# A change to a kernel

A Trainium2 kernel in Tile. Each change is traced through the code before it is run; then its result is given, and at the end why.

## The inputs

From the reference program:

~~~python
D_MODEL = 1024
BATCH = 1
SEQ = 1024
DEPTH = 2
DEC_BATCH = 8
DEC_SEQ = 1
PAST_LEN = 2048
PAGE_SIZE = 128
HEAD_DIM = 64
DILATED_GROUPS = ((128, 1), (512, 4), (2048, 16))
N_DIL = len(DILATED_GROUPS)
HEADS_PER_GROUP = 4
ATT_QKV = N_DIL * HEADS_PER_GROUP * HEAD_DIM
ATT_OUT = HEADS_PER_GROUP * HEAD_DIM
CONV_DIM = D_MODEL - ATT_OUT
CONV_WIDTH = 31
D_IN = 3 * ATT_QKV + 2 * CONV_DIM
D_FF = 4 * D_MODEL
ROT_DIM = HEAD_DIM // 4
ROPE_THETA = 500000.0
BLK = 128
ATT_SCALE = HEAD_DIM ** -0.5
RMS_EPS = 1e-6
LN_EPS = 1e-5
NEG_INF = -1e30
kernel_name = "hybrid_dilated_attn_conformer_decoder_step"
_drawn_inputs = setup_inputs
def setup_inputs(seed: int = 0) -> dict:
    key = jax.random.key(seed)
    ks = jax.random.split(key, 20)
    f32 = jnp.float32
    def nrm(k, shape, scale):
        return jax.random.normal(k, shape, f32) * scale
    def kv_shape(w):
        return (DEPTH, DEC_BATCH, 2, min(w, PAST_LEN), HEADS_PER_GROUP, HEAD_DIM)
    return {
        "x_prompt": nrm(ks[0], (BATCH, SEQ, D_MODEL), 1.0),
        "x_sample": nrm(ks[1], (DEC_BATCH, DEC_SEQ, D_MODEL), 1.0),
        "cache_kv_w128": nrm(ks[2], kv_shape(DILATED_GROUPS[0][0]), 1.0),
        "cache_kv_w512": nrm(ks[3], kv_shape(DILATED_GROUPS[1][0]), 1.0),
        "cache_kv_w2048": nrm(ks[4], kv_shape(DILATED_GROUPS[2][0]), 1.0),
        "state_conv": nrm(ks[5], (DEPTH, DEC_BATCH, CONV_WIDTH - 1, CONV_DIM), 0.5),
        "w_in": nrm(ks[6], (DEPTH, D_MODEL, D_IN), D_MODEL ** -0.5),
        "w_o": nrm(ks[7], (DEPTH, D_MODEL, D_MODEL), D_MODEL ** -0.5),
        "conv_w": nrm(ks[8], (DEPTH, CONV_WIDTH, CONV_DIM), CONV_WIDTH ** -0.5),
        "conv_b": nrm(ks[9], (DEPTH, CONV_DIM), 0.02),
        "conv_ln_g": 1.0 + nrm(ks[10], (DEPTH, CONV_DIM), 0.02),
        "conv_ln_b": nrm(ks[11], (DEPTH, CONV_DIM), 0.02),
        "norm_mix": 1.0 + nrm(ks[12], (DEPTH, D_MODEL), 0.02),
        "norm_ffn": 1.0 + nrm(ks[13], (DEPTH, D_MODEL), 0.02),
        "w_up": nrm(ks[14], (DEPTH, D_MODEL, D_FF), D_MODEL ** -0.5),
        "w_down": nrm(ks[15], (DEPTH, D_FF, D_MODEL), D_FF ** -0.5),
        "norm_final": 1.0 + nrm(ks[16], (D_MODEL,), 0.02),
    }
def setup_inputs(seed=0):
    import zlib
    import numpy as np
    out = dict(_drawn_inputs(seed))
    spreads = {}
    factors = {'conv_ln_g': 3.756, 'conv_ln_b': 4.519, 'norm_final': 8.102, 'norm_ffn': 4.282}
    for name, (base, spread) in spreads.items():
        noise = np.random.default_rng([zlib.crc32(name.encode()), seed]).standard_normal(out[name].shape)
        drawn = base * np.exp(spread * noise) if base else spread * noise
        out[name] = jnp.asarray(drawn.astype(out[name].dtype))
    for name, factor in factors.items():
        out[name] = (out[name] * factor).astype(out[name].dtype)
    return out
~~~

## The kernel

This version passes the check below. Parts that the changes do not touch are left out, as marked.

~~~python
from contextlib import ExitStack, contextmanager, nullcontext
import concourse.bass as bass
import concourse.tile as tile
from concourse import mybir
from concourse._compat import with_exitstack
F32 = mybir.dt.float32
F32R = mybir.dt.float32r
AF = mybir.ActivationFunctionType
ALU = mybir.AluOpType
AX = mybir.AxisListType
PSUM = bass.MemoryType.PSUM
DRAM = bass.MemoryType.DRAM
P = 128
D = 1024
KD = D // P
SEQ = 1024
NB = 8
TOK = SEQ + NB
# ... lines 19 to 21 left out
CD = 768
NCT = CD // P
# ... lines 24 to 27 left out
BANKS = {'mm': 2, 'sc': 2, 'tr': 2, 'pv': 1, 'ln': 1}
# ... lines 29 to 38 left out
TH = TOK // 2
TQ = TH // 2
# ... lines 41 to 48 left out
SCORES_LATER = 600
# ... lines 50 to 79 left out
):
    nc = tc.nc
    const = ctx.enter_context(tc.tile_pool(name="const", bufs=1))
    wp = ctx.enter_context(tc.tile_pool(name="wp", bufs=1))
    xs = ctx.enter_context(tc.tile_pool(name="xs", bufs=1))
    tp = ctx.enter_context(tc.tile_pool(name="tp", bufs=1))
    dp = ctx.enter_context(tc.tile_pool(name="dp", bufs=1, space=DRAM))
    state = {"piece": 0, "next": 0, "bank": 0, "norm": 1, "lent": []}
    def open_banks(name):
        state["scope"] = ExitStack()
        state["ps"] = state["scope"].enter_context(tc.tile_pool(name=name, bufs=1, space=PSUM, reuse_waits="tile"))
# ... lines 91 to 96 left out
    def bank(tag, name):
        return state["ps"].tile([P, 512], F32, tag=tag, name=name, bufs=BANKS[tag])
# ... lines 99 to 108 left out
    def ps_s(name):
        return state["ps"].tile([P, 2, 256], F32, tag="sc", name=name, bufs=2)
    def ps_t(name):
        return state["ps"].tile([P, 4, P], F32, tag="tr", name=name, bufs=2)
    def ps_o(name):
        return state["ps"].tile([P, 4, P], F32, tag="pv", name=name, bufs=1)
# ... lines 115 to 133 left out
    def later(off):
        tc.cur_priority += off
        yield
        tc.cur_priority -= off
# ... lines 138 to 143 left out
        raw = pool.tile([P, 2, 256], F32, tag=tag, name=f"raw{i}", bufs=bufs)
# ... lines 145 to 171 left out
    for l in range(DEPTH):
        for b in range(NB):
            for kv in range(2):
                for g, (win, _) in enumerate(GROUPS):
                    n = (win - 1) * 256
                    src = caches[g][l, b, kv].rearrange("t h d -> (t h d)")
                    dst = kvs[g][l, b, kv].rearrange("t h d -> (t h d)")
# ... lines 179 to 186 left out
    class InOrder:
        def __init__(self):
            self.last = None
        def __call__(self, emit):
            with tc.issue_after(self.last.ins) if self.last else nullcontext():
# ... lines 192 to 195 left out
    def big(name, dt=F32):
        return tp.tile([P, TOK], dt, tag="big", name=name, bufs=3)
    def act(k, name):
        return tp.tile([P, TOK], F32, tag="act", name=name, bufs=NCT) if k < NCT else big(name)
    def spare(name):
        return tp.tile([P, TOK], F32, tag="out", name=name, bufs=2)
    def norm_split(xk, gcol, nm, by_chunks=False):
        xh, xl, acc = [], [], None
        for k in range(KD):
            x = xk(k)
            h = xs.tile([P, TOK], F32R, tag="xh", name=f"xh{nm}_{k}", bufs=8)
            lo = xs.tile([P, TOK], F32R, tag="xl", name=f"xl{nm}_{k}", bufs=8)
            for a, b in ((0, CHUNKS[1][0]), (CHUNKS[1][0], TOK)) if k == 0 and by_chunks else ((0, TOK),):
                nc.scalar.activation(h[:, a:b], x[:, a:b], AF.Copy, scale=gcol(k))
                nc.vector.scalar_tensor_tensor(lo[:, a:b], x[:, a:b], gcol(k), h[:, a:b].bitcast(F32), op0=ALU.mult, op1=ALU.subtract)
            xh.append(h)
            xl.append(lo)
            if acc is None:
                acc = tp.tile([P, TOK], F32, tag="acc", name=f"acc{nm}", bufs=1)
            with later(NORM_LATER):
                if k == 0:
                    nc.scalar.activation(acc, x, AF.Square)
                else:
                    sq = spare(f"sq{nm}_{k}")
# ... lines 220 to 223 left out
    def newton(y, v, t):
        nc.vector.scalar_tensor_tensor(t, y, -0.5, y, op0=ALU.mult, op1=ALU.mult)
        nc.vector.tensor_tensor(t, t, v, op=ALU.mult)
        nc.vector.scalar_tensor_tensor(y, t, 1.5, y, op0=ALU.add, op1=ALU.mult)
    def rstd_from(acc, n, eps, nm, tmp, rounds, bank_of=ps_x, more=()):
# ... lines 229 to 231 left out
        for chunks in rounds:
            p = bank_of(f"rs{nm}{chunks[0][0]}")
            at, m = [], 0
            for lo, w in chunks:
# ... lines 236 to 240 left out
                at.append(m)
# ... lines 242 to 244 left out
            nc.vector.tensor_scalar(v, p[:, :m], 1.0 / n, eps, op0=ALU.mult, op1=ALU.add)
            nc.scalar.activation(y, p[:, :m], AF.Abs_reciprocal_sqrt, scale=1.0 / n, bias=eps_of[eps])
            newton(y, v, t)
            for (lo, w), a in zip(chunks, at):
# ... lines 249 to 252 left out
                nc.scalar.activation(acc[:, lo:lo + w], b[:, :w], AF.Copy)
    def quarter_sums(p, sq, first=True, last=True):
        m = TH // 4
        for q in range(4):
            state["sum"] = nc.tensor.matmul(p[32 * q:32 * q + 32, 0:m], ones[:, 0:32], sq[:, m * q:m * q + m], start=first, stop=last,
                                            tile_position=(0, 32 * q), skip_group_check=True)
    def rstd_sums(acc, a, nm, p, more=()):
# ... lines 260 to 263 left out
    def power(p, nm):
        m = TH // 4
        r = big(f"rh{nm}")
        v, y, t = (r[:, 130 * j:130 * j + m] for j in range(3))
        nc.vector.tensor_scalar(v, p[:, :m], 1.0 / D, 1e-6, op0=ALU.mult, op1=ALU.add)
# ... lines 269 to 271 left out
    def rstd_spread(y, acc, a, bank_of):
        m = TH // 4
        for c in range(2):
            b = bank_of(f"rbh{a}{c}")
            for q in range(2):
                state["sum"] = nc.tensor.matmul(b[:, m * q:m * q + m], spread[:, 2 * c + q, :], y, start=True, stop=True)
            nc.scalar.activation(acc[:, a + TQ * c:a + TQ * c + TQ], b[:, :TQ], AF.Copy)
# ... lines 279 to 284 left out
    def layer(l, x_dram, xin, last):
        nm = f"L{l}"
        xh, xl, rstd, norm_rest = xin
        with ExitStack() as pa:
# ... lines 289 to 291 left out
            def columns():
                rd = dp.tile([TOK], F32, tag="rd", name=f"rd{nm}", bufs=1)
# ... lines 294 to 306 left out
            with tc.issue_after(state["load"].ins):
# ... lines 308 to 310 left out
            c_t = [None] * NCT
# ... lines 312 to 318 left out
            def utmp(name):
                return ap_.tile([P, CW - 1 + SEQ], F32, tag="u", name=name, bufs=2)[:, 0:TOK]
            def fir(l, j, u, c):
                hw = SEQ // 2
                bx = ap_.tile([P, 2, hw + 16], F32, tag="bx", name=f"bx{nm}_{j}", bufs=1)
                b, xs_ = bx[:, 0], bx[:, 1]
                nc.vector.tensor_tensor(xs_[:, 0:hw + 15], u[:, 0:SEQ + 30:2], u[:, 1:SEQ + 30:2], op=ALU.add)
                nc.gpsimd.memset(b[:, 0:1], 0.0)
# ... lines 327 to 339 stand in the diff
                return bx
            def glu(j, pieces):
                gt = big(f"gt{nm}_{j}")
                u = ap_.tile([P, CW - 1 + SEQ], F32, tag="u", name=f"u{nm}_{j}", bufs=2)
                us = ap_.tile([P, NB, CW], F32, tag="us", name=f"us{nm}_{j}", bufs=1)
                nc.sync.dma_start(us[:, :, 0:CW - 1], stateT[l, j])
                nc.gpsimd.memset(u[:, 0:CW - 1], 0.0)
                for f, chunks in ((1, QUARTERS[2:]), (0, QUARTERS[2:]), (1, QUARTERS[:2]), (0, QUARTERS[:2])) if norm_rest and j == 0 \
# ... lines 348 to 351 left out
                    for lo, w in chunks:
                        ps.append(ps_mm(f"glu{nm}_{j}{f}{lo}"))
# ... lines 354 to 357 left out
                    for (lo, w), p in zip(chunks, ps):
                        if f == 1:
                            with later(-min(GATE_SOON, tc.cur_priority)):
                                nc.vector.tensor_tensor(gt[:, lo:lo + w], p[:, :w], rstd[:, lo:lo + w], op=ALU.mult)
                        else:
                            wr = min(w, SEQ - lo)
                            nc.vector.scalar_tensor_tensor(u[:, CW - 1 + lo:CW - 1 + lo + wr], p[:, :wr], 0.5, rstd[:, lo:lo + wr],
                                                           op0=ALU.mult, op1=ALU.mult)
                            if w > wr:
                                nc.vector.scalar_tensor_tensor(us[:, :, CW - 1], p[:, wr:w], 0.5, rstd[:, SEQ:],
                                                               op0=ALU.mult, op1=ALU.mult)
                    if f == 1 and chunks[0][0] == 0:
                        nc.scalar.activation(gt, gt, AF.Tanh, scale=0.5)
                nc.vector.scalar_tensor_tensor(u[:, CW - 1:], gt[:, 0:SEQ], 1.0, u[:, CW - 1:], op0=ALU.add, op1=ALU.mult)
                nc.vector.scalar_tensor_tensor(us[:, :, CW - 1], gt[:, SEQ:], 1.0, us[:, :, CW - 1], op0=ALU.add, op1=ALU.mult)
# ... lines 373 to 376 left out
                with later(CONV_LATER):
                    bx = fir(l, j, u, c)
                    tmp = bx.rearrange("p a b -> p (a b)")[:, 0:NB * CW].rearrange("p (b t) -> p b t", b=NB)
                    nc.vector.tensor_tensor(tmp, us, cwt[:, l, j, :].unsqueeze(1).to_broadcast([P, NB, CW]), op=ALU.mult)
                    nc.vector.tensor_reduce(c[:, SEQ:], tmp, axis=AX.X, op=ALU.add)
                    nc.vector.tensor_scalar(c[:, SEQ:], c[:, SEQ:], prow(l, "cb", j), None, op0=ALU.add)
            def proj(pieces, g, f, name):
                z = big(name)
                for lo, w in QCHUNKS:
# ... lines 386 to 388 left out
                    if g == 0:
                        nc.scalar.activation(z[:, lo:lo + wr], p[:, :wr], AF.Copy)
                    elif g == 1:
                        nc.scalar.activation(z[:, 0:SEQ].rearrange("p (q i) -> p q i", q=4)[:, :, lo // 4:(lo + wr) // 4],
                                             by_group(p[:, :wr], 1), AF.Copy)
                    else:
                        nc.scalar.activation(z[:, 0:SEQ].rearrange("p (r c) -> p r c", r=16)[:, :, lo // 16:(lo + wr) // 16],
                                             by_group(p[:, :wr], 2), AF.Copy)
                    if w > wr:
                        nc.scalar.activation(z[:, SEQ:], p[:, wr:w], AF.Copy)
                return z
            def sample_rows(zz, g, o):
# ... lines 401 to 404 left out
                nc.scalar.activation(z, t[:NB, 0:2, :].rearrange("p a b -> p (a b)"), AF.Copy, scale=rcs)
                return z
            def kv_out(g, n, kv, h0, nh, src):
                o = kvp[g][l, kv, :, h0:h0 + nh, :].rearrange("t h d -> t (h d)")
                if g == 0:
                    if n == 7:
                        nc.scalar.dma_start(o, src)
                elif g == 1:
                    if n % 2 == 1:
                        nc.scalar.dma_start(o.rearrange("(i q) d -> q i d", q=4)[n // 2], src)
                else:
                    nc.scalar.dma_start(o.rearrange("(c r) d -> r c d", r=16)[2 * n:2 * n + 2], src)
            def v_unit(g, pieces):
                zz = [proj(pieces, g, f, f"zv{nm}_{g}{f}") for f in range(2)]
                vt[g] = []
                for n0 in range(0, 8, 2):
# ... lines 421 to 424 left out
                    for i in range(2):
                        n = n0 + i
                        v = ap_.tile([P, 256], F32, tag="v", name=f"v{nm}_{g}{n}", bufs=VB)
                        nc.scalar.activation(v, t[:, i, :], AF.Copy, scale=rc[:, g, n:n + 1])
                        kv_out(g, n, 1, 0, 4, v)
                        vt[g].append(v)
# ... lines 431 to 434 left out
            def rotary(z, cos, sin, tmp):
                two = lambda a: a.rearrange("p n m (s e) -> p n m s e", s=2)
                nc.vector.tensor_tensor(two(tmp), two(z)[:, :, :, ::-1], two(sin), op=ALU.mult)
                nc.vector.tensor_tensor(z, z, cos, op=ALU.mult)
                nc.vector.tensor_tensor(z, z, tmp, op=ALU.add)
            def spread_q(p, zq):
                for b0 in range(0, NB, 4):
# ... lines 442 to 444 left out
                    nc.vector.tensor_tensor(dq, ident[:NB, b0:b0 + 4].unsqueeze(2).to_broadcast([NB, 4, P]),
                                            zq.unsqueeze(1).to_broadcast([NB, 4, P]), op=ALU.mult)
                    qb = ps_x(f"qb{nm}_{p}{b0}")
                    nc.tensor.matmul(qb, ones[:NB, :], dq.rearrange("b c d -> b (c d)"), start=True, stop=True)
                    nc.vector.tensor_tensor(kc, kc, qb.rearrange("p (b d) -> p b d", b=4), op=ALU.mult)
# ... lines 450 to 452 left out
            def qk_unit(g, p, pieces):
# ... lines 454 to 468 left out
                nc.vector.tensor_tensor(prod, z[:, 0:P], z[:, P:256], op=ALU.mult)
# ... lines 470 to 473 left out
                for half in range(2):
                    tq, tk = ps_t(f"tq{nm}_{g}{p}{half}"), ps_t(f"tk{nm}_{g}{p}{half}")
                    for two in range(2):
# ... lines 477 to 483 left out
                        for i in range(2):
                            nc.scalar.activation(st[:, i, :], t[:, i, :], AF.Copy, scale=rc[:, g, n0 + i:n0 + i + 1])
# ... lines 486 to 494 left out
                    nc.scalar.activation(q, tq, AF.Copy, scale=-ASCALE)
                    nc.scalar.activation(kT[:, 4 * half:4 * half + 4, :], tk, AF.Copy)
                    qT.append(q)
                return qT, kT
            def attend(g, p, qT, kT):
                if g not in stat:
                    stat[g] = ap_.tile([P, 8, 8], F32, tag="stat", name=f"stat{nm}_{g}", bufs=2)
                o_t = spare(f"O{nm}_{g}{p}")
                O = o_t[:, 0:SEQ]
                for half in range(2):
                    po = ps_o(f"po{nm}_{g}{p}{half}")
                    for n0 in range(4 * half, 4 * half + 4, 2):
                        tiles = []
                        sh = [ps_s(f"s{nm}_{g}{p}{n0}{h}") for h in range(2)]
                        for i in range(2):
                            n = n0 + i
                            blocks = (n - 1, n) if (g == 0 and n > 0) or (g == 1 and n % 2 == 1) else (n,)
                            tiles.append((n, blocks, P * len(blocks)))
# ... lines 513 to 517 left out
                        for i, (n, blocks, w) in enumerate(tiles):
                            sm = ap_.tile([P, 2, 256], F32, tag="sm", name=f"sm{nm}_{g}{p}{n}", bufs=2)
                            sms.append(sm)
# ... lines 521 to 528 left out
                        for sm, (n, blocks, w) in zip(sms, tiles):
# ... lines 530 to 535 left out
                            nc.scalar.activation(pT[:, :2 * nbk, :], pt[:, :2 * nbk, :], AF.Copy)
# ... lines 537 to 542 left out
                    if g == 0:
                        nc.scalar.activation(O[:, 512 * half:512 * half + 512], po.rearrange("p n t -> p (n t)"), AF.Copy)
                    elif g == 1:
                        nc.scalar.activation(O.rearrange("p (b i q) -> p q b i", b=2, q=4)[:, 2 * half:2 * half + 2],
                                             po.rearrange("p (q b) i -> p q b i", q=2), AF.Copy)
                    else:
                        nc.scalar.activation(by_group(O, 2)[:, 8 * half:8 * half + 8],
                                             po.rearrange("p n (r c) -> p (n r) c", r=2), AF.Copy)
# ... lines 551 to 563 left out
                        else:
                            nc.gpsimd.dma_start(sd.rearrange("(c r) s -> r c s", r=16)[2 * n:2 * n + 2], stat[g][:, n, :])
                    nc.gpsimd.dma_start(mst[:, g - 1], sd.rearrange("(n p) s -> p n s", p=P))
            def sample_scores(g):
                dil = GROUPS[g][1]
                for b in range(0, NB, 2):
                    kc = ap_.tile([P, 2, 256], F32, tag="kvc", name=f"kc{nm}_{g}{b}", bufs=2)
                    qb = ap_.tile([P, 2, 256], F32, tag="kvc", name=f"qb{nm}_{g}{b}", bufs=2)
# ... lines 572 to 578 stand in the diff
            mst = ap_.tile([P, 2, 8, 8], F32, tag="mst", name=f"mst{nm}")
            def sample_softmax():
                pt = ps_t(f"sT{nm}")
                for g in range(3):
                    nc.tensor.transpose(pt[:32, g, :], srow[:, g, :], ident)
                sT = ap_.tile([32, 3, P], F32, tag="sm", name=f"sTs{nm}", bufs=2)
                nc.vector.tensor_copy(sT, pt[:32, 0:3, :])
                pn = ps_t(f"pm{nm}")
                nc.tensor.matmul(pn[:32, 0, 0:12], sel_t, snew.rearrange("p h g -> p (h g)"), start=True, stop=True)
                dg = ap_.tile([32, 3, 4], F32, tag="dg", name=f"dm{nm}")
                nc.vector.tensor_tensor(dg, pn[:32, 0, 0:12].rearrange("p (h g) -> p g h", g=3),
                                        sel[:, NB:].unsqueeze(1).to_broadcast([32, 3, 4]), op=ALU.mult)
# ... lines 591 to 595 left out
                nc.vector.tensor_scalar(sm[:, 2:3], sm[:, 0:1], sm[:, 1:2], -ASCALE, op0=ALU.max, op1=ALU.mult)
# ... lines 597 to 600 left out
                nc.vector.tensor_scalar(sT, sT, sm[:, 6:7], None, op0=ALU.mult)
                nc.vector.tensor_scalar(sn, sn, sm[:, 6:7], None, op0=ALU.mult)
# ... lines 603 to 608 left out
                nc.vector.tensor_tensor(dg, sn.unsqueeze(1).to_broadcast([32, 4, 3]),
                                        sel[:, NB:].unsqueeze(2).to_broadcast([32, 4, 3]), op=ALU.mult)
# ... lines 611 to 615 left out
            def sample_values(pk_s, pn_s):
                vacc = []
                for g in range(3):
                    for i in range(2):
# ... lines 620 to 622 left out
                        else:
                            vc = utmp(f"vc{nm}_{g}{i}")[:, 0:SEQ].rearrange("p (b h d) -> p b h d", b=4, h=4)
                            vacc.append(vc)
# ... lines 626 to 628 left out
                        nc.vector.tensor_tensor(v3, v3, pk_s[:, g, 16 * i:16 * i + 16].unsqueeze(2).to_broadcast([P, 16, HD]),
                                                op=ALU.mult)
# ... lines 631 to 633 left out
                for g in range(3):
                    vn = ap_.tile([NB, 4, HD], F32, tag="kvc", name=f"vnew{nm}_{g}", bufs=2)
                    nc.gpsimd.dma_start(vn.rearrange("p h d -> p (h d)"), vdram[g])
                    nc.vector.tensor_tensor(vn, vn, pn_s[:, :, g:g + 1].to_broadcast([NB, 4, HD]), op=ALU.mult)
# ... lines 638 to 650 left out
            def merge(p):
# ... lines 652 to 659 left out
                for g in range(3):
                    nc.vector.tensor_tensor(ww[:, g], top[g], mx, op=ALU.subtract)
                nc.scalar.activation(ww, ww, AF.Exp, scale=-1.0)
                nc.vector.tensor_tensor(dn, ww[:, 0], den[0], op=ALU.mult)
                for g in (1, 2):
                    nc.vector.tensor_tensor(t, ww[:, g], den[g], op=ALU.mult)
                    nc.vector.tensor_tensor(dn, dn, t, op=ALU.add)
                nc.vector.reciprocal(dn, dn)
                for g in range(3):
                    nc.vector.tensor_tensor(ww[:, g], ww[:, g], dn, op=ALU.mult)
                for g in (0, 2, 1):
# ... lines 671 to 675 left out
                    for half in range(2):
# ... lines 677 to 679 left out
                        nc.scalar.activation(wb, ww[:, g, 4 * half:4 * half + 4, :].unsqueeze(3).to_broadcast([P, 4, 2, HD]),
                                             AF.Copy)
                        for i in range(4):
                            nc.tensor.transpose(pw[:, i, :], wb[:, i].rearrange("p h d -> p (h d)"), ident)
                        nc.vector.tensor_tensor(O[:, cs], O[:, cs], pw.rearrange("p a b -> p (a b)"), op=ALU.mult)
                        if g > 0:
                            nc.vector.tensor_tensor(att[p][:, cs], att[p][:, cs], O[:, cs], op=ALU.add)
            def conv_norm():
                acc = tp.tile([P, TOK], F32, tag="acc", name=f"lnacc{nm}", bufs=1)
                nc.vector.tensor_tensor(acc, c_t[0], c_t[1], op=ALU.add)
                for j in range(2, NCT):
                    nc.vector.tensor_tensor(acc, acc, c_t[j], op=ALU.add)
                for lo, w in CHUNKS:
                    p = ps_x(f"mu{nm}_{lo}")
                    nc.tensor.matmul(p[:, :w], ones, acc[:, lo:lo + w], start=True, stop=True)
                    nc.vector.tensor_scalar(acc[:, lo:lo + w], p[:, :w], 1.0 / CD, None, op0=ALU.mult)
                for j in range(NCT):
                    nc.vector.tensor_tensor(c_t[j], c_t[j], acc, op=ALU.subtract)
                for j in range(NCT):
# ... lines 699 to 705 left out
                for j in range(NCT):
                    nc.vector.tensor_tensor(c_t[j], c_t[j], acc, op=ALU.mult)
                    nc.scalar.activation(c_t[j], c_t[j], AF.Silu, scale=prow(l, "lg", j), bias=prow(l, "lb", j))
            state["lent"] = ["mm", "mm", "sc", "sc", "pv", "tr"]
            ready = {}
            for what, *at in STEPS:
                if what in ("g", "v", "qk"):
                    pieces = [early.pop(0) if early else next_piece() for _ in range(4)]
# ... lines 714 to 737 left out
            def cat_split(k, src, halves):
                h = xs.tile([P, TOK], F32R, tag="xh", name=f"ch{nm}_{k}", bufs=8)
                lo = xs.tile([P, TOK], F32R, tag="xl", name=f"cl{nm}_{k}", bufs=8)
                if halves:
# ... lines 742 to 746 left out
                    nc.vector.tensor_tensor(lo[:, SEQ:], src[:, SEQ:], h[:, SEQ:].bitcast(F32), op=ALU.subtract)
                else:
                    nc.scalar.activation(h, src, AF.Copy)
                    nc.vector.tensor_tensor(lo, src, h.bitcast(F32), op=ALU.subtract)
                ch[k], cl[k] = h, lo
            x = []
            def x_again():
                t = act(len(x), f"x{nm}_{len(x)}")
                nc.scalar.dma_start(t, x_dram(len(x)))
                x.append(t)
            for j in range(NCT):
# ... lines 758 to 780 left out
        state["scope"].close()
        with ExitStack() as pb:
# ... lines 783 to 787 left out
            def parts_of(op, name):
                out = []
                for i in range(2):
                    if op in ("t3", "b11", "t2", "t1", "b12"):
                        hl = [xs.tile([P, TOK], F32R, tag=t, name=f"{op}{t}{name}{i}", bufs=8) for t in ("xh", "xl")]
                    else:
                        hl = [bp.tile([P, TOK], F32R, tag=t, name=f"{op}{t}{name}{i}", bufs=6) for t in ("oh", "ol")]
                    out.append(tuple(t.rearrange("p (k t) -> p k t", k=2) for t in hl))
                return out
            def held(ids):
                h, lo = (bp.tile([P, TOK], F32R, tag=t, name=f"{t}w{ids[0]}", bufs=6) for t in ("oh", "ol"))
                out = []
                for j, i in enumerate(ids):
                    raw = load_piece(i, wp, "raw", RAW)
                    hv, lv = (t[:, 512 * j:512 * j + 512].rearrange("p (a b) -> p a b", a=2) for t in (h, lo))
                    nc.scalar.activation(hv, raw, AF.Copy)
                    nc.vector.tensor_tensor(lv, raw, hv.bitcast(F32), op=ALU.subtract)
                    out.append((hv, lv))
                return out
            def block(out, f, pieces, parts, first, last):
                for q in range(2):
                    for k, (h, lo_t) in enumerate(parts):
                        wh, wl = (t[:, k % 2, P * f:P * f + P] for t in pieces[k // 2])
                        h, lo_t = (t[:, TQ * q:TQ * q + TQ] for t in (h, lo_t))
                        o = out[:, q, 0:TQ]
                        nc.tensor.matmul(o, wh, h, start=first and k == 0, stop=False, skip_group_check=True)
                        nc.tensor.matmul(o, wh, lo_t, start=False, stop=False, skip_group_check=True)
                        state["mm"] = nc.tensor.matmul(o, wl, h, start=False, stop=last and k == len(parts) - 1, skip_group_check=True)
            i0 = state["next"]
            with later(-min(PIECE_SOON, tc.cur_priority)):
                last_un = [piece_at(i) for i in (i0, i0 + 1, i0 + 2)]
                last_att, first_att = piece_at(i0 + 6), piece_at(i0 + 3)
            with later(-min(GROUP_SOON, tc.cur_priority)):
                w_att = [first_att, *held((i0 + 4, i0 + 5)), last_att]
                w0 = {"a11": held((base, base + 1)), "a21": held((base + 4, base + 5))}
            acc = tp.tile([P, TOK], F32, tag="acc", name=f"accf{nm}", bufs=1)
            class Norm:
                def __init__(self, a):
                    self.a, self.sq, self.n = a, [], 0
                def take(self, k):
# ... lines 828 to 834 left out
                    sq = spare(f"sqf{nm}{k}{self.a}")[:, 0:TH]
                    nc.scalar.activation(sq, xk, AF.Square)
                    if self.n > KD - 2 and not self.a:
                        self.sq.append(sq)
# ... lines 839 to 843 left out
                def spread(self):
                    b, m = pair("pa" if self.a else "pb", f"rbf{nm}{self.a}"), TH // 4
                    for q in range(4):
                        state["sum"] = nc.tensor.matmul(b[:, q // 2, m * (q % 2):m * (q % 2) + m], spread[:, q, :], self.y, start=True,
                                                        stop=True, skip_group_check=True)
                    nc.scalar.activation(acc[:, self.a:self.a + TH].rearrange("p (q n) -> p q n", q=2), b[:, :, 0:TQ], AF.Copy)
                def scale(self, ks):
                    for k in ks:
                        xk = x[k][:, self.a:self.a + TH]
                        mm = nc.vector.scalar_tensor_tensor(xk, xk, prow(l, "ffn", k), acc[:, self.a:self.a + TH], op0=ALU.mult, op1=ALU.mult)
# ... lines 854 to 857 left out
            def add_to(k, a, p):
                xo = x[k][:, a:a + TH].rearrange("p (q n) -> p q n", q=2)
                with later(-min(LAST_SOON, tc.cur_priority)):
                    return nc.vector.tensor_tensor(xo, xo, p[:, :, 0:TQ], op=ALU.add)
            def projection(t, beside=(), scaling=()):
# ... lines 863 to 876 left out
                        beside[f]()
                for f in range(2):
                    block(out[f], f, w_att[3:], cat(range(2), a), False, True)
                    take(6 + f, out[f])
                for un in range(3):
                    for f in range(2):
                        p = pair(("pb", "pa", "pb")[un], f"wa{nm}{t}{un}{f}")
# ... lines 884 to 898 stand in the diff
            projection(0)
            nc.scalar.activation(first_table, x[0][:, 0:1], AF.Abs_reciprocal_sqrt)
            scales = [lambda k=k: norms[0].scale((k,)) for k in range(KD)]
            projection(1, (norms[0].sums, norms[0].spread),
                       (*scales[4:], *splits("b21", b21), *scales[:4], *splits("b11", b11)))
            with later(-min(GROUP_SOON, tc.cur_priority)):
                w0 |= {"a12": [piece_at(base + 2), piece_at(base + 3)], "a22": [piece_at(base + 6), piece_at(base + 7)]}
            c0 = {}
            def first_chunk(t, beside={}):
                names = ("f11", "f21") if t == 0 else ("f12", "f22")
                out = {}
                o = ("b21", "b11") if t == 0 else ("b22", "b12")
                steps = [(names[i % 2], blk, o[i // 2], f) for i, blk in enumerate(("a12", "a22", "a11", "a21")) for f in range(2)]
                if t == 0:
                    steps = [steps[i] for i in (0, 1, 2, 4, 5, 3, 6, 7)]
                for n, blk, op, f in steps:
                    first = (n, f) not in out
                    if first:
                        out[n, f] = pair("pa" if n[1:2] == "1" else "pb", f"{n}u{nm}{f}")
                    parts = [(h[:, k, :], lo_t[:, k, :]) for h, lo_t in ops[op] for k in range(2)]
                    with tc.issue_after(state["mm"].ins) if t == 0 else nullcontext():
                        block(out[n, f], f, w0[blk], parts, first, not first)
                    if (n, blk, f) in beside:
                        beside[n, blk, f]()
                    if not first:
                        if f == 0:
                            c0[n] = (tp.tile([P, TOK], F32, tag="acc", name=f"f21{nm}_0", bufs=1) if n == "f21" else
# ... lines 926 to 932 stand in the diff
                with tc.issue_after(state["mm"].ins):
                    emit()
                state["mm"] = state["sum"]
            first_chunk(0, {("f11", "a11", 0): lambda: tied(norms[1].sums), ("f11", "a11", 1): lambda: tied(norms[1].spread)})
            order = InOrder()
            scales = [lambda k=k: norms[1].scale((k,)) for k in range(KD)]
            for emit in (*scales[4:], *splits("b22", b22), *scales[:4], *splits("b12", b12)):
                order(emit)
            first_chunk(1)
            o = ops["t2"] = parts_of("t2", f"U{nm}")
            ops["t1"] = None
            for i in range(4):
                nc.vector.tensor_tensor(b11(i), b12(i), b11(i), op=ALU.subtract)
            for i in range(2):
                t2 = big(f"t2{nm}_{i}").rearrange("p (k t) -> p k t", k=2)
                for j in range(2):
                    nc.vector.tensor_tensor(t2[:, j, :], b22(2 * i + j), b11(2 * i + j), op=ALU.subtract)
                nc.scalar.activation(o[i][0], t2, AF.Copy)
                nc.vector.tensor_tensor(o[i][1], t2, o[i][0].bitcast(F32), op=ALU.subtract)
                for j in range(2):
                    nc.vector.tensor_tensor(b21(2 * i + j), b21(2 * i + j), t2[:, j, :], op=ALU.subtract)
# ... lines 954 to 961 stand in the diff
                    raw[blk] = [load_piece(idx(blk, i), *((wp, "raw", RAW) if blk == "a12" else (bp, "rawb", 7))) for i in range(2)]
# ... lines 963 to 969 stand in the diff
                    elif step == "s4" and order is LAST:
                        todo = []
                    else:
                        return
                    if (step == "s4") == (order is LAST):
                        todo.append(("s4", "a12", "s2", ALU.subtract))
                    for o, a, b, op in todo:
# ... lines 977 to 979 left out
                with later(-min(GROUP_SOON, tc.cur_priority)):
                    for blk in ("a12", "a11", "a21", "a22"):
                        load(blk)
                for blk, op in order:
                    with later(-min(SUMS_SOON if early and blk == "s2" else GROUP_SOON, tc.cur_priority)):
                        sums(blk)
                    with later(-min(GROUP_SOON, tc.cur_priority)):
# ... lines 987 to 989 left out
                    tag, first, last = {"a12": ("d", True, True), "a11": ("a", True, False), "s2": ("a", False, False),
# ... lines 991 to 993 left out
                    for q, f in ((0, 0), (0, 1), (1, 0), (1, 1)) if by_quarters else ((0, 0), (1, 0), (0, 1), (1, 1)):
# ... lines 995 to 999 left out
                        with tc.issue_after(beside["last"][-1].ins) if beside.get("last") else nullcontext():
                            for k in range(4):
                                wh, wl = (t[:, k % 2, P * f:P * f + P] for t in w[k // 2])
                                h, lo_t = (t[:, k % 2, TQ * q:TQ * q + TQ] for t in ops[op][k // 2])
                                o = out[:, q, 0:TQ]
# ... lines 1005 to 1009 left out
                        if by_quarters:
                            with later(-LAST_SOON):
                                beside["ending"](lambda: drain(blk, f, q, out[:, q, 0:TQ]))
                            if (blk, q, f) in beside:
                                beside[blk, q, f]()
                        elif q == 1:
                            with later(-LAST_SOON if order is LAST else 0):
                                drain(blk, f, None, out[:, :, 0:TQ])
# ... lines 1018 to 1020 left out
            fd = [dp.tile([7, P, TOK], F32, tag=f"fd{g}", name=f"fd{nm}_{g}", bufs=1) for g in range(NG)]
            at = {op: i for i, (_, op) in enumerate(PRODUCTS)}
            two = lambda t: t.rearrange("p (f q n) -> p f q n", f=2, q=2)
            def fold(g, c):
                t = {n: big(f"{n}f{nm}_{g}") for n in ("t3", "t2", "t4")}
                t["t1"], t["b11"], t["b21"], t["b22"] = c["f12"], c["f11"], c["f21"], c["f22"]
                for o, a, b in (("t3", "b22", "t1"), ("t1", "t1", "b11"), ("t2", "b22", "t1"), ("t4", "b21", "t2")):
                    nc.vector.tensor_tensor(t[o], t[a], t[b], op=ALU.subtract)
# ... lines 1029 to 1031 left out
            for g in range(1, NG):
                c = {}
                def drain(step, f, _, p, g=g, c=c):
                    def room(n):
                        if f == 0:
                            c[n] = tp.tile([P, TOK], F32, tag="act", name=f"{n}{nm}_{g}", bufs=NCT)
                        return two(c[n])[:, f]
                    def square(n):
                        if f == 1:
                            nc.vector.scalar_tensor_tensor(c[n], c[n], 0.0, c[n], op0=ALU.max, op1=ALU.mult)
# ... lines 1042 to 1045 left out
                    if step == "a12":
                        nc.scalar.activation(room("f11"), p, AF.Copy)
                    elif step == "a11":
                        add("f11")
                    elif step == "s2":
                        nc.scalar.activation(room("f12"), p, AF.Copy)
                    elif step == "s1":
                        nc.scalar.activation(room("f22"), p, AF.Copy)
                    elif step == "s3":
                        add("f22")
                    elif step == "s4":
                        add("f12")
                    else:
                        nc.scalar.activation(room("f21"), p, AF.Relu)
                        if f == 1:
                            nc.scalar.activation(c["f21"], c["f21"], AF.Square)
                group(f"U{nm}_{g}", lambda blk, i, g=g: base + 16 * g + {"a11": 0, "a12": 2, "a21": 4, "a22": 6}[blk] + i, drain, early=g == 1)
                fold(g, c)
            y = []
            for k in range(KD):
                t = act(k, f"y{nm}_{k}")
                nc.scalar.dma_start(t, x_scr[:, k, :])
                y.append(t)
            for c in range(NG // 2):
                ops.clear()
                for _, op in PRODUCTS:
                    o = ops[op] = parts_of(op, f"D{nm}_{c}")
                    for i in range(2):
                        h, lo_t = o[i]
                        nc.gpsimd.dma_start(lo_t.rearrange("p k t -> p (k t)").bitcast(F32), fd[2 * c + i][at[op]])
                        if op not in ("b22", "t4"):
                            nc.scalar.activation(h, lo_t.bitcast(F32), AF.Copy)
                            nc.vector.tensor_tensor(lo_t, lo_t.bitcast(F32), h.bitcast(F32), op=ALU.subtract)
                def last_operands():
                    for op in ("b22", "t4"):
                        for h, lo_t in ops[op]:
                            nc.scalar.activation(h, lo_t.bitcast(F32), AF.Copy)
                            with tc.issue_after(state["lo"].ins):
                                nc.vector.tensor_tensor(lo_t, lo_t.bitcast(F32), h.bitcast(F32), op=ALU.subtract)
                for u in range(2):
                    def drain(step, f, q, p, u=u):
# ... lines 1087 to 1091 left out
                        for m, t in {"a12": ((0, 0),), "a11": ((0, 0),), "s2": ((0, 1),), "s1": ((1, 1),), "s3": ((1, 1),),
# ... lines 1093 to 1095 left out
                    group(f"D{nm}_{c}{u}", lambda blk, i, c=c, u=u: base + 16 * (2 * c + i) + 8 + 4 * u
                          + {"a11": 0, "a12": 1, "a21": 2, "a22": 3}[blk], drain,
                          *((LAST, last.steps(y, pair)) if c == NG // 2 - 1 and u == 1 else
                            (PRODUCTS, {("s1",): last_operands} if u == 0 else {})))
            state["next"] = base + 16 * NG
        if l < DEPTH - 1:
            open_banks(f"ps{l + 1}")
    early = []
# ... lines 1104 to 1114 left out
    class Last:
        def __init__(self, l):
            self.l = l
        def steps(self, y, pair):
# ... lines 1119 to 1246 left out
    for l in range(DEPTH):
        src = (lambda k: xT[:, k, :]) if l == 0 else (lambda k: x_scr[:, k, :])
# ... lines 1249 to 1253 left out
def _constants(np):
# ... lines 1255 to 1263 left out
    t2 = 16 * (i % 64)[:, None] + 2 * n[None, :] + (i // 64)[:, None]
# ... lines 1265 to 1273 left out
    return masks, rope, np.ascontiguousarray(rope_s), np.eye(P, dtype=np.float32), sel, np.ascontiguousarray(sel[:, 0:NB].T)
# ... lines 1275 to 1308 left out
def _build(arrays):
# ... lines 1310 to 1312 left out
    ins = [nc.dram_tensor(f"in_{i}_dram", a.shape, mybir.dt.from_np(a.dtype), kind="ExternalInput").ap()
# ... lines 1314 to 1335 left out
~~~

## The check

Each version is built for the chip and then run in the instruction-level simulator with its race detector on. The run must end, and the outputs must be finite and agree with the reference within bounds. A version can fail by a data race, a semaphore race, a deadlock, NaN or inf, wrong values, a read of memory that it has not written, or a refusal by the build. The simulator fills memory that was never written with NaN and refuses most reads of bytes that still belong to an earlier tile. Tile gives a tile its slot at its first write; tiles of one tag take their slots in the order in which the code first writes them, while other ready work may be reordered; a deadlock over slots is found when the kernel is built. The race detector takes semaphore waits and drains, with what follows from them, as order. Queue order serves between TensorE's matmuls and transposes, except in the row-tile case below; on another engine it does not order a compute instruction's write after an earlier compute instruction's read, whatever the distance. It also counts as data races, when nothing orders them, two engines on one PSUM bank and 32-partition quadrant, reads included; two matmuls from different row tiles of one tiling mode into one bank and quadrant; and two Pool instructions in which different Q7 cores both read or both write the same 16 partitions, the cores being counted from each operand's start partition. A wait on an engine's compute instruction covers its earlier compute instructions. Most reads of SBUF or PSUM bytes last written under another tensor's name are refused, padding included.

## Change 1, to the kernel above

~~~diff
--- before.py
+++ after.py
@@ -327,13 +327,14 @@
                 runs = ((c[:, 0:hw], 16, lambda m: u[:, 30 - 2 * m:30 - 2 * m + SEQ:2], lambda m: cwt[:, l, j, 30 - 2 * m:31 - 2 * m]),
                         (b[:, 1:hw + 1], 15, lambda m: u[:, 31 - 2 * m:30 - 2 * m + SEQ:2], lambda m: cwt[:, l, j, 29 - 2 * m:30 - 2 * m]),
                         (c[:, hw:SEQ], 16, lambda m: xs_[:, 15 - m:15 - m + hw], lambda m: hsum[:, l, j, m:m + 1]))
+                steps = state["steps"] = []
                 for (dst, taps, src, tap), bs in zip(runs, (prow(l, "cb", j), None, cb2[:, l, j:j + 1])):
                     if bs is None:
                         nc.scalar.activation(dst, src(0), AF.Copy, scale=tap(0))
                     else:
                         nc.scalar.activation(dst, src(0), AF.Identity, scale=tap(0), bias=bs)
                     for m in range(1, taps):
-                        nc.vector.scalar_tensor_tensor(dst, src(m), tap(m), dst, op0=ALU.mult, op1=ALU.add)
+                        steps.append(nc.vector.scalar_tensor_tensor(dst, src(m), tap(m), dst, op0=ALU.mult, op1=ALU.add))
                 nc.vector.tensor_tensor(c[:, hw:SEQ], c[:, hw:SEQ], c[:, 0:hw], op=ALU.subtract)
                 nc.vector.tensor_tensor(c[:, hw:SEQ], c[:, hw:SEQ], b[:, 1:hw + 1], op=ALU.subtract)
                 nc.vector.tensor_tensor(c[:, 0:hw], c[:, 0:hw], b[:, 0:hw], op=ALU.add)
@@ -572,7 +573,7 @@
                     nc.sync.dma_start(kc, caches[g][l, b:b + 2, 0].rearrange("b (i s) h d -> i s b (h d)", s=dil)[:, 0])
                     nc.gpsimd.dma_start(qb.rearrange("p b d -> p (b d)"),
                                         qdram[g][b:b + 2, :].rearrange("b d -> (b d)").unsqueeze(0).to_broadcast([P, 512]))
-                    with later(SCORES_LATER):
+                    with later(SCORES_LATER), tc.issue_after(state["steps"][5 + 6 * b].ins):
                         nc.vector.tensor_tensor(kc, kc, qb, op=ALU.mult)
                         nc.vector.tensor_reduce(srow[:, g, 4 * b:4 * b + 8], kc.rearrange("p b (h d) -> p (b h) d", d=HD),
                                                 axis=AX.X, op=ALU.add)
@@ -884,15 +885,16 @@
                         block(p, f, w_att[un:un + 1], cat(range(2), a), True, True)
                         take(2 * un + f, p)
             ops = {}
-            def splits(op, src):
+            def splits(op, src, behind=None):
                 o = ops[op] = parts_of(op, f"U{nm}")
                 def split(i):
                     h, lo_t = (t[:, i % 2, :] for t in o[i // 2])
-                    nc.scalar.activation(h, src(i), AF.Copy)
+                    with tc.issue_after(behind.ins) if behind else nullcontext():
+                        nc.scalar.activation(h, src(i), AF.Copy)
                     return nc.vector.tensor_tensor(lo_t, src(i), h.bitcast(F32), op=ALU.subtract)
                 return [lambda i=i: split(i) for i in range(4)]
-            def split_tokens(op, src):
-                for split in splits(op, src):
+            def split_tokens(op, src, behind=None):
+                for split in splits(op, src, behind):
                     split()
             b11, b12 = (lambda i: x[i][:, 0:TH]), (lambda i: x[i][:, TH:])
             b21, b22 = (lambda i: x[4 + i][:, 0:TH]), (lambda i: x[4 + i][:, TH:])
@@ -926,7 +928,7 @@
                                      spare(f"f11{nm}_0") if n == "f11" else
                                      tp.tile([P, TOK], F32, tag="act", name=f"{n}{nm}_0", bufs=NCT))
                         o = c0[n].rearrange("p (f q n) -> p f q n", f=2, q=2)[:, f]
-                        nc.scalar.activation(o, out[n, f][:, :, 0:TQ], AF.Relu)
+                        state["read"] = nc.scalar.activation(o, out[n, f][:, :, 0:TQ], AF.Relu)
                         if f:
                             nc.scalar.activation(c0[n], c0[n], AF.Square)
             def tied(emit):
@@ -954,8 +956,8 @@
             split_tokens("t1", b11)
             for i in range(4):
                 nc.vector.tensor_tensor(b12(i), b22(i), b12(i), op=ALU.subtract)
-            split_tokens("t3", b12)
-            split_tokens("t4", b21)
+            split_tokens("t3", b12, state["read"])
+            split_tokens("t4", b21, state["read"])
             def group(name, idx, drain, order=PRODUCTS, beside={}, early=False):
                 raw, w = {}, {}
                 def load(blk):
@@ -963,7 +965,7 @@
                 def sums(step):
                     if step == "s2":
                         for n in ("s1", "s2"):
-                            t = tp.tile([P, TOK], F32, tag="act", name=f"{n}{name}", bufs=NCT) if early else spare(f"{n}{name}")
+                            t = big(f"{n}{name}") if early and n == "s2" else spare(f"{n}{name}")
                             raw[n] = [t[:, 512 * i:512 * i + 512].rearrange("p (a b) -> p a b", a=2) for i in range(2)]
                         todo = [("s1", "a21", "a22", ALU.add), ("s2", "s1", "a11", ALU.subtract), ("s3", "a11", "a21", ALU.subtract)]
                         raw["s3"], raw["s4"] = raw["a21"], raw["s2" if order is LAST else "a12"]
~~~

### Trace

1. The diff, hunk by hunk.
 - `fir`: the DVE multiply-adds are appended to `state["steps"]`. Operands, slots and order do not change.
 - `sample_scores`: the DVE ops of each b trip gain an issue-order edge from `state["steps"][5 + 6 * b]`.
 - `splits` / `split_tokens`: an optional `behind` puts the ScalarE copy into `h` behind a given instruction.
 - `first_chunk`: `state["read"]` records the ScalarE Relu that drains a PSUM pair into `c0[n]`.
 - `t3` and `t4` splits: they pass `state["read"]`. Tags involved are xh/xl (`t3`) and oh/ol (`t4`). The sources are `b12(i)` and `b21(i)`, views of the x tiles.
 - `sums`: with `early`, s1 moves from tag "act" to tag "out" (2 slots), and s2 moves from "act" to "big" (3 slots).

2. `steps` indices. `runs` has taps 16, 15, 16, so `range(1, taps)` gives 15 + 14 + 15 = 44 entries, numbered 0 to 43. `for b in range(0, NB, 2)` gives b = 0, 2, 4, 6, hence 5, 17, 29, 41. The last, 41, is below 44. Index 5 lies in the first run, 17 in the second (15 to 28), and 29 and 41 in the third (29 to 43). All are VectorE instructions, as are the multiply and reduce they order. Whether a `fir` comes before the first `sample_scores` depends on STEPS, which is left out.

3. Can that edge close a cycle? The recorded `fir` instruction was traced earlier. It reads `u`, `xs_`, `cwt`, `hsum` and writes `c` or `b`, none of which is kvc. kvc has 2 slots, and each trip takes both (`kc`, `qb`), so trip b = 2 can load both only after the multiply and the reduce of trip 0, which follow step 5. Trip 2 follows step 17, trip 6 follows step 41. Step 17 does not read a kvc tile. No printed line makes a `fir` step wait for a score. The edge only adds order, and the data waits of `kc` and `qb` stay, so no race arises there.

4. What is `state["read"]` at the `t3` call? `first_chunk(1)` is the last call before it. Its names are `("f12", "f22")`, and its steps in order are (f12, a12, 0), (f12, a12, 1), (f22, a22, 0), (f22, a22, 1), (f12, a11, 0), (f12, a11, 1), (f22, a21, 0), (f22, a21, 1). The Relu is issued where `not first`: f12/0, f12/1, f22/0, f22/1. So `state["read"]` ends as the Relu that writes half f = 1 of `c0["f22"]`. It is a ScalarE instruction, the same engine as the `h` copy, so the edge applies.

5. Where does that Relu write? The printed lines give f21 the tag "acc", f11 the tag "out" through `spare`, and every other name `tp.tile([P, TOK], F32, tag="act", name=f"{n}{nm}_0", bufs=NCT)`. So f12 and f22 both take slots of "act". NCT = 768 / 128 = 6, so there are six slots. A tile gets its slot at its first write: for `c0["f12"]` the Relu f12/0, for `c0["f22"]` the Relu f22/0.

6. Who holds "act" at that point? `x_again` creates `act(len(x), ...)`, and `act` uses tag "act" for k < 6. x[0] to x[5] therefore fill all six slots, and x[6], x[7] lie in "big". The views read up to x[7] (`x[4 + i]`, i = 3), so all eight exist. They are live here: `b11` and `b12` are x[0..3], `b21` and `b22` are x[4..7]. `c_t` tiles share the tag, but x needed all six slots, so those are gone already.

7. When does each of the six free up? A tile's release depends on all its accessors.
 - x[0]: read and rewritten by `b12(i) - b11(i)`, by the `t1` split, by `b22(i) - b12(i)`, and last by the `t3` split, whose `src(0)` is `b12(0)` = x[0][:, TH:]. The same holds for x[1], x[2], x[3] with i = 1, 2, 3.
 - x[4]: rewritten by `b21 - t2`, then read by the `t4` split at i = 0. x[5] likewise at i = 1.
 So every "act" slot is released only after a split of `t3` or `t4`.

8. Was this possible before the change? The `t3` split needs xh/xl slots. b11, b12, t2 and t1 take 2 tiles each, which is 8 of 8, so `t3` waits until a pair is released; b12 is released by the last matmuls of `first_chunk(1)`. Those matmuls need PSUM pairs and operands, not `c0`. So the order could be matmuls, then the `t3` split, then x[0] released, then Relu f12/0, with f22/0 after another x. No cycle existed there, only a dependence of the Relus on the splits.

9. With the change. The `t3` copy of i = 0 carries an edge from Relu f22/1. All four `t3` copies and all four `t4` copies carry it, because `behind` is passed for every i. Relu f22/1 writes the `c0["f22"]` tile, whose slot is claimed at Relu f22/0, after `c0["f12"]` in the same tag. Neither can have a slot until an x is released. The x tiles wait for copies that wait for Relu f22/1. The cycle is: `t3` copy(0) → Relu f22/1 → slot of `c0["f22"]` → release of x[0..5] → `t3` / `t4` copy.

10. Does anything open it? Could x[4] or x[5] escape? No: `t4` is also gated. Could the edge be dropped as not binding? It is an ordering between two instructions of one engine, so the scheduler must place the Relu first, and it cannot allocate the Relu's output. Could f12 reuse a seventh slot? `bufs=NCT` is 6 on every printed use of "act". The moved s1 and s2 are traced later and free nothing here. The finding stands on every schedule.

11. Remaining place: `sums` with `early`. "out" has 2 slots, one held by f11_0, so s1 can take the other. "big" has 3, with x[6], x[7] released after `t4`. Each s tile covers 512 × 2 = 1024 of TOK = 1032 columns. `raw["s1"]` and `raw["s2"]` are written by the `todo` ops before use. No separate fault shows.

12. Weighing. The score edges are harmless as printed. The `behind` edge closes a certain loop over the "act" slots, and a slot deadlock is found when the kernel is built, before any value or race could be checked. The forecast is a deadlock.

Verdict before the run: it deadlocks (chance of passing: 4 in 100).

### Result

The version deadlocked.

~~~text
DeadlockException: Deadlock detected!
Tile raw109_7492 (needed by I-7493, InstDMACopy from kernel.py::145) is waiting for a slot of tag 'rawb' of pool 'B0' (bufs=7); all of that tag's slots are held by raw108_7490, raw92_7026, raw93_7028, raw96_7031, raw97_7033, raw98_7036, raw99_7038.
Tile raw111_7487 (needed by I-7488, InstDMACopy from kernel.py::145) is waiting for a slot of tag 'raw' of pool 'wp' (bufs=3); all of that tag's slots are held by raw110_7485, raw94_7021, raw95_7024.
Tile f12L0_0_6857 (needed by I-6858, InstActivation from kernel.py::931) is waiting for a slot of tag 'act' of pool 'tp' (bufs=6); all of that tag's slots are held by xL0_0_5403, xL0_1_5411, xL0_2_5419, xL0_3_5427, xL0_4_5435, xL0_5_5443.
Tile pdUL0_10_7049 (needed by I-7050, InstMatmult from kernel.py::1007) is waiting for a slot of tag 'pb' of pool 'pf0' (bufs=2); all of that tag's slots are held by f22uL00_6783, f22uL01_6808.
Tile paUL0_10_7110 (needed by I-7111, InstMatmult from kernel.py::1007) is waiting for a slot of tag 'pa' of pool 'pf0' (bufs=2); all of that tag's slots are held by f12uL00_6733, f12uL01_6758.
If the tiles on a line above must be live at the same time, raise bufs= for their tag or give some of them another tag.
  line 1326, in kernel: nc = _build(arrays)
  line 1318, in _build: with tile.TileContext(nc, schedule_with_timeline_sim=True) as tc:
~~~

## Trying a fix

Step 9 found this fault: f12L0_0_6857 waits at line 931 for one of the six act slots, held by xL0_0 to xL0_5. The t3 copies need no Relu's result, so dropping their edge frees x[0] to x[3]; the t4 edge can stay.

~~~diff
--- before.py
+++ after.py
@@ -957,5 +957,5 @@
             for i in range(4):
                 nc.vector.tensor_tensor(b12(i), b22(i), b12(i), op=ALU.subtract)
-            split_tokens("t3", b12, state["read"])
+            split_tokens("t3", b12)
             split_tokens("t4", b21, state["read"])
             def group(name, idx, drain, order=PRODUCTS, beside={}, early=False):
~~~

The t3 splits run once the last matmuls of first_chunk(1) free b12's xh and xl tiles, and release x[0] to x[3]. Two of those four slots serve f12 and f22, whose last Relu lets t4 go. What remains is s2 in big, likely behind three fold tiles, and s1 in out beside f11; both seem to drain. The left-out lines and the score edges in layer 1 are the main risk. Chance of passing: 84 in 100.

The patched version passed the check.

The run confirms that ungating the `t3` copies is enough for the build and the check; the patched version was not run on a chip. The patch cures the fault. It gives up one part of the change: the `t3` copies are no longer held behind the last Relu of `first_chunk(1)`, while the `t4` copies still are. The score edges, the `t4` edge and the moved `s1` and `s2` passed together, and no run tested any of them alone.

## Why change 1 failed

The rule that decides the case is in the check's description: a tile gets its slot at its first write. The trace adds that a slot comes free only after its holder's last access. An issue-order edge therefore also waits for whatever slot the awaited instruction's output needs. Before the change the `t3` and `t4` copies waited for no Relu of `first_chunk(1)`, so they could finish with the x tiles first and hand their slots on.

On a chip. The build stops while the instructions are being ordered, so no program exists and nothing reaches a chip.

The trace in hindsight. The real cause was reached. Step 9 decided it, by closing the loop from the `t3` copy through the last Relu and the 'act' slots back to the x tiles, with steps 5 to 7 supplying the slots and their holders. The patched version bears this out: with the `t3` edge gone and the `t4` edge kept, it passes.

The claim in step 6 that the `c_t` tiles were gone rested on left-out lines; the message settles it. Step 2 left the place of `fir` before the scores open. The deadlock was raised on leaving the `TileContext`, after the kernel code had been traced, so `state["steps"]` existed when the scores were traced. The patched version passes with the score edges in place, which agrees with steps 3 and 12 that they are harmless. It also agrees with step 11 on the moved `s1` and `s2`.

To carry over. When an issue-order edge is added in front of reads of a tile, find which slots the awaited instruction, and the ones it must follow, need, and check that enough slots of that tag can come free without the reads that the edge delays. One delayed holder does no harm while other slots come free: the kept `t4` edge delays the release of x[4] and x[5], and x[0] to x[3] still supply `f12` and `f22`.
